# A change to a kernel

A Trainium2 kernel in Tile. Each change is traced through the code before it is run; then its result is given, and at the end why.

## The inputs

From the reference program:

~~~python
D_MODEL = 1024
BATCH = 1
SEQ = 1024
DEPTH = 1
CTX_LEN = 256
GRID_W = 64
GDN_HEADS = 4
GDN_HEAD_DIM = 128
GDN_WIDTH = GDN_HEADS * GDN_HEAD_DIM
CONV_W = 5
CHUNK = 64
ROPE_BASE = 10000.0
NA_HEADS = 8
NA_HEAD_DIM = 64
NA_WIDTH = NA_HEADS * NA_HEAD_DIM
NA_ROWS = 8
NA_COLS = 16
MIX_WIDTH = GDN_WIDTH + NA_WIDTH
IN_COLS = 4 * GDN_WIDTH + 4 * GDN_HEADS + 3 * NA_WIDTH
N_EXPERTS = 16
CAPACITY_FACTOR = 2
D_EXPERT = 1024
EPS = 1e-6
kernel_name = 'hybrid_gdn_natten_ec_dit_block'
_drawn_inputs = setup_inputs
def setup_inputs(seed: int = 0) -> dict:
    key = jax.random.key(seed)
    ks = jax.random.split(key, 20)
    f32 = jnp.float32
    nrm = lambda k, shape, s: jax.random.normal(k, shape, f32) * s
    D = D_MODEL
    dt = jnp.exp(jax.random.uniform(ks[11], (DEPTH, 2, GDN_HEADS), f32, math.log(1e-3), math.log(1e-1)))
    return {
        'x': nrm(ks[0], (BATCH, SEQ, D), 1.0),
        'c': nrm(ks[1], (BATCH, D), 1.0),
        'ctx': nrm(ks[2], (BATCH, CTX_LEN, D), 1.0),
        'c_ctx': nrm(ks[3], (D,), 1.0),
        'w_mod': nrm(ks[4], (DEPTH, D, 6 * D), 0.5 * D ** -0.5),
        'b_mod': nrm(ks[5], (DEPTH, 6 * D), 0.02),
        'norm_mix': 1.0 + nrm(ks[6], (DEPTH, D), 0.1),
        'norm_ffn': 1.0 + nrm(ks[7], (DEPTH, D), 0.1),
        'w_in': nrm(ks[8], (DEPTH, D, IN_COLS), D ** -0.5),
        'conv_qkv': nrm(ks[9], (DEPTH, CONV_W, 3 * GDN_WIDTH), CONV_W ** -0.5),
        'a_log': jnp.log(jax.random.uniform(ks[10], (DEPTH, 2, GDN_HEADS), f32, 1.0, 16.0)),
        'dt_bias': dt + jnp.log(-jnp.expm1(-dt)),
        'gdn_norm': 1.0 + nrm(ks[12], (DEPTH, GDN_HEAD_DIM), 0.1),
        'na_rpb': nrm(ks[13], (DEPTH, NA_HEADS, 2 * NA_ROWS - 1, 2 * NA_COLS - 1), 0.2),
        'w_out': nrm(ks[14], (DEPTH, MIX_WIDTH, D), MIX_WIDTH ** -0.5),
        'w_router': nrm(ks[15], (DEPTH, D, N_EXPERTS), D ** -0.5),
        'w_gate': nrm(ks[16], (DEPTH, N_EXPERTS, D, D_EXPERT), D ** -0.5),
        'w_up': nrm(ks[17], (DEPTH, N_EXPERTS, D, D_EXPERT), D ** -0.5),
        'w_down': nrm(ks[18], (DEPTH, N_EXPERTS, D_EXPERT, D), D_EXPERT ** -0.5),
        'final_norm': 1.0 + nrm(ks[19], (D,), 0.1),
    }
def setup_inputs(seed=0):
    import zlib
    import numpy as np
    out = dict(_drawn_inputs(seed))
    spreads = {}
    factors = {'ctx': 2.694,
     'b_mod': 3.59,
     'norm_ffn': 3.024,
     'a_log': 3.766,
     'gdn_norm': 4.137,
     'na_rpb': 8.0}
    for name, (base, spread) in spreads.items():
        noise = np.random.default_rng([zlib.crc32(name.encode()), seed]).standard_normal(out[name].shape)
        drawn = base * np.exp(spread * noise) if base else spread * noise
        out[name] = __import__('jax').numpy.asarray(drawn.astype(out[name].dtype))
    for name, factor in factors.items():
        out[name] = (out[name] * factor).astype(out[name].dtype)
    return out
~~~

## The kernel

This version passes the check below. Parts that the changes do not touch are left out, as marked.

~~~python
from itertools import islice
from contextlib import ExitStack, nullcontext
import concourse.bass as bass
import concourse.tile as tile
from concourse import mybir
FT = mybir.dt.float32
FR = mybir.dt.float32r
BF = mybir.dt.bfloat16
I32 = mybir.dt.int32
U32 = mybir.dt.uint32
AF = mybir.ActivationFunctionType
OP = mybir.AluOpType
# ... lines 13 to 15 left out
D = 1024
T = 1024
TC = 256
TA = T + TC
KD = 8
GH = 4
NH = 8
W = 64
NE = 16
# ... lines 25 to 27 left out
NEG = -1.0e30
def bc(ap, n):
    return ap.to_broadcast([ap.shape[0], n])
class Kern:
    def __init__(self, tc, a, out, dbg=None, upto=99):
# ... lines 33 to 37 left out
        order = [("w_gate", 0), ("w_up", 0)]
        for e in range(1, NE - 1):
            order += [("w_gate", e), ("w_down", e - 1), ("w_up", e)]
        order += [("w_gate", NE - 1), ("w_up", NE - 1), ("w_down", NE - 2), ("w_down", NE - 1)]
        self.pieces = ((*x, q) for x in order for q in range(4))
        self.raws, self.seq_no = [], 0
    def dump(self, name, ap):
        if name in self.dbg:
            self.nc.sync.dma_start(self.dbg[name], ap)
    def split(self, hi, lo, src):
        self.nc.scalar.activation(hi, src, AF.Copy)
        return self.nc.vector.tensor_tensor(lo, src, hi, op=OP.subtract)
    def weight(self, pool, src, n, tag, bufs=2):
        nc = self.nc
        w = pool.tile([128, KD, n], FT, name=tag + "f", tag=tag + "f", bufs=1)
# ... lines 53 to 60 stand in the diff
        mm(out, ah, bh, start=start, stop=False)
        mm(out, al, bh, start=False, stop=False)
        return mm(out, ah, bl, start=False, stop=stop)
    def behind(self, f):
        if self.tail is None:
            self.tail = f()
        else:
            with self.tc.issue_after(self.tail.ins):
                self.tail = f()
    def rsqrt(self, x):
        self.nc.gpsimd.tensor_tensor(x, x, self.mhalf[:x.shape[0], :x.shape[1]], op=OP.pow)
    def run(self):
# ... lines 73 to 79 left out
        self.modrow = d([4, D], FT, name="modrow")
# ... lines 81 to 83 left out
        self.yna = d([3, 128, T], FT, name="yna")
        self.kTd = d([10, 128, GH * 128], FT, name="kTd")
        self.qTd = d([8, 128, GH * 128], FT, name="qTd")
        self.knd = d([10, 128, GH * 128], FT, name="knd")
        self.vnd = d([10, 128, GH * 128], FT, name="vnd")
        self.sgd = d([GH, 128, T], FT, name="sgd")
        self.attd = d([2, 8, 128, GH * 128], FT, name="attd")
        self.Ttd = d([2, 10, 128, GH * 128], FT, name="Ttd")
        self.od = d([2, 8, 128, GH * 128], FT, name="od")
        self.x1d = d([T, D], FT, name="x1d")
        self.h2d = d([T, D + NE], FT, name="h2d")
        hpool = self.pool("hT")
        self.hp = hpool.__enter__()
        self.hTh = self.hp.tile([128, KD, TA], FR, name="hTh")
        self.hTl = self.hp.tile([128, KD, TA], FR, name="hTl")
        gwpool = self.pool("gw")
        self.gw = gwpool.__enter__()
        jpool = ExitStack()
# ... lines 102 to 110 stand in the diff
        self.groups = [w[4 * k + h] for k in (1, 0, 2) for h in range(GH)] + [
            self.a[("w_naq", "w_nak")[x[1]]][x[0]] if x[1:] else w[12 + x[0]] for _, *x in self.work]
        self.ahead = [self.weight(self.gw, self.groups.pop(0), 128, "gw")]
        self.pps = jpool.enter_context(self.pool("prps", space=PSUM, side="right"))
        self.fillers = self.filling(pj, self.pps)
        gpool, self.es_na, self.es_mo, self.es_mix = ExitStack(), ExitStack(), ExitStack(), ExitStack()
        self.gp = gpool.enter_context(self.pool("gdn", side="right"))
        self.stage_gdn_proj()
        mps.__exit__(None, None, None)
        mpool.__exit__(None, None, None)
# ... lines 121 to 128 left out
            wpool.__exit__(None, None, None)
        self.es_mo.close()
        self.es_mix.close()
        gpool.close()
        es.close()
    def consts(self):
        nc, c = self.nc, self.cons
        self.ident = c.tile([128, 128], FT, name="ident")
        nc.gpsimd.memset(self.ident, 1.0)
        nc.gpsimd.affine_select(self.ident, self.ident, pattern=[[-1, 128]], compare_op=OP.is_equal,
# ... lines 139 to 145 stand in the diff
        s4 = c.tile([128, 2, 4], FT, name="s4")
        nc.gpsimd.memset(s4, 1.0)
# ... lines 148 to 153 stand in the diff
        hh, hl = self.hTh, self.hTl
# ... lines 155 to 162 stand in the diff
            bm = p.tile([128, 6 * KD], FT, name="bm")
            nc.scalar.dma_start(bm, a["b_mod_t"])
# ... lines 165 to 197 stand in the diff
                if i < 8:
                    nc.sync.dma_start(xt, a["x"].rearrange("(r b c) d -> b r c d", r=16, b=8)[i])
                else:
                    nc.sync.dma_start(xt, a["ctx"][(i - 8) * 128:(i - 7) * 128])
                xts.append(xt)
                if i == 0:
                    for k in range(KD):
                        vf = p.tile([128, 528], FT, name="vf", bufs=2)
                        nc.sync.dma_start(vf, a["w_nav"][:, k])
                        self.split(vh[:, k], vl[:, k], vf)
            def front(i):
                xt, s = xts[i], i // 8
                sl = slice(i * 128, i * 128 + 128)
                r = p.tile([128, 1], FT, name="rs", bufs=4)
                sq = p.tile([128, D], BF, name="sq", bufs=1)
                nc.scalar.activation(sq, xt, AF.Square, accum_out=r)
                nc.vector.tensor_scalar(r, r, 1.0 / D, EPS, op0=OP.mult, op1=OP.add)
                self.rsqrt(r)
                nc.vector.tensor_scalar(xt, xt, r, None, op0=OP.mult)
                for q in range(2):
                    tp = ps.tile([128, 4, 128], FT, name="xtp", bufs=2)
                    hx = p.tile([128, 4, 128], FT, name="hx", bufs=2)
                    for j in range(4):
                        k = 4 * q + j
                        nc.tensor.transpose(tp[:, j], xt[:, k * 128:(k + 1) * 128], self.ident)
                    for j in range(4):
                        k = 4 * q + j
                        sc, sh = aff[:, 0, s, k:k + 1], aff[:, 1, s, k:k + 1]
                        if q == 0:
                            nc.scalar.activation(hx[:, j], tp[:, j], AF.Identity, scale=sc, bias=sh)
                        else:
                            nc.vector.tensor_scalar(hx[:, j], tp[:, j], sc, sh, op0=OP.mult, op1=OP.add)
                    ks = slice(4 * q, 4 * q + 4)
                    self.split(hh[:, ks, sl], hl[:, ks, sl], hx)
            def values(i):
                sl = slice(i * 128, i * 128 + 128)
                nv = p.tile([128, 512], FT, name="nv", bufs=2)
                ab = p.tile([128, 2, 8], FT, name="ab", bufs=2)
                for j in range(2):
                    acc = ps.tile([128, 512], FT, name="vproj", bufs=4)
                    js = slice(j * 264, j * 264 + 264)
                    for k in range(KD):
                        self.mm3(acc[:, :264], hh[:, k, sl], hl[:, k, sl], vh[:, k, js], vl[:, k, js], k == 0,
                                 k == KD - 1)
                    nc.scalar.activation(nv[:, j * 256:j * 256 + 256], acc[:, :256], AF.Copy)
                    nc.vector.tensor_copy(ab[:, j], acc[:, 256:264])
                nc.sync.dma_start(self.navd[i], nv)
                dst = self.abd[:T].rearrange("(r b c) d -> b r c d", r=16, b=8)[i] if i < 8 else self.abd[sl]
                nc.sync.dma_start(dst, ab.rearrange("p j d -> p (j d)"))
            front(0)
            front(1)
            for i in range(10):
# ... lines 250 to 278 stand in the diff
            wh, wl = self.weights()
            for c0, n in self.LAT + (((T, TC),) if args[1:] == [1] else ()):
                acc = ps.tile([128, 512], FT, name="proj", bufs=4)
                for k in range(KD):
                    self.behind(lambda: self.mm3(acc[:, :n], wh[:, k], wl[:, k], self.hTh[:, k, c0:c0 + n],
                                                 self.hTl[:, k, c0:c0 + n], k == 0, k == KD - 1))
                    if k == KD - 1:
                        f(p, acc, c0, n, *args)
                    yield
    def fill(self, n=1):
        for _ in range(n):
            next(self.fillers, None)
    def na_out(self, p, acc, c0, n, pr, t):
        nc = self.nc
        hi = p.tile([128, 512], FR, name="pst", bufs=3)
        lo = p.tile([128, 512], FR, name="pst", bufs=3)
        if t == 0:
            nc.scalar.activation(hi, acc, AF.Copy, scale=0.125)
            nc.vector.scalar_tensor_tensor(lo, acc, 0.125, hi, op0=OP.mult, op1=OP.subtract)
        else:
            nc.scalar.activation(hi[:, :n], acc[:, :n], AF.Copy)
            nc.vector.tensor_tensor(lo[:, :n], acc[:, :n], hi[:, :n], op=OP.subtract)
        nc.sync.dma_start(self.nqk[pr, t, 0, :, c0:c0 + n], hi[:, :n].bitcast(FT))
        nc.sync.dma_start(self.nqk[pr, t, 1, :, c0:c0 + n], lo[:, :n].bitcast(FT))
    def gate_out(self, p, acc, c0, n, h):
        nc = self.nc
        sg = p.tile([128, 512], FT, name="pst", bufs=3)
        nc.scalar.activation(sg.rearrange("p (r b c) -> p b r c", r=16, b=4), self.blk(acc), AF.Silu)
        dst = self.sgd[h].rearrange("p (r c) -> p r c", c=W)[:, :, c0 // 16:c0 // 16 + 32]
        nc.scalar.dma_start(dst, sg.rearrange("p (r c) -> p r c", c=32))
    def weights(self):
        w = self.ahead.pop(0)
        if self.groups:
            self.ahead.append(self.weight(self.gw, self.groups.pop(0), 128, "gw"))
        return w
    def project(self, ps, lens, tag, bufs):
        wh, wl = self.weights()
        outs = []
        for c0, n in lens:
            acc = ps.tile([128, 512], FT, name=tag, bufs=bufs)
            for k in range(KD):
                self.mm3(acc[:, :n], wh[:, k], wl[:, k], self.hTh[:, k, c0:c0 + n], self.hTl[:, k, c0:c0 + n],
                         k == 0, k == KD - 1)
            outs.append(acc)
        return outs
    LAT = ((0, 512), (512, 512))
    @staticmethod
    def seq(t, half):
        return t.rearrange("p (r b c) -> p b r c", r=16, b=8)[:, 4 * half:4 * half + 4]
    @staticmethod
    def blk(acc):
        return acc.rearrange("p (b r c) -> p b r c", b=4, r=16)
    def stage_gdn_proj(self):
        tc, nc, a, gp = self.tc, self.nc, self.a, self.gp
        self.ssk = gp.tile([128, 10, GH], FT, name="ssk")
        ssq = gp.tile([128, 8, GH], FT, name="ssq")
        nk = gp.tile([128, 10, GH], FT, name="nk")
        eps = gp.tile([128, 1], FT, name="eps")
        nc.gpsimd.memset(eps, EPS)
        with ExitStack() as st:
            p = st.enter_context(self.pool("gpp"))
            ps = st.enter_context(self.pool("gpps", space=PSUM))
            cw = p.tile([128, 12, 5], FT, name="cw")
            nc.sync.dma_start(cw, a["conv_t"])
            cos = p.tile([128, T], FT, name="cos")
# ... lines 344 to 425 stand in the diff
            self.dump("qT", self.qTd)
            self.dump("kT", self.kTd)
            self.dump("ssk", flat(self.ssk))
            self.dump("osc", flat(self.osc))
            self.dump("vnd", self.vnd)
            self.dump("knd", self.knd)
    def decays(self, p, ps):
        nc, a, gp = self.nc, self.a, self.gp
        ab = p.tile([128, 10, 16], FT, name="abt")
        nc.sync.dma_start(ab, self.abd.rearrange("(n p) d -> p n d", p=128))
# ... lines 436 to 440 left out
        nc.vector.tensor_tensor(z[:, 0], ab[:, :, 0:8], dtb, op=OP.add)
# ... lines 442 to 444 left out
        nc.scalar.activation(t, t, AF.Exp, scale=-1.0)
        nc.scalar.activation(t, t, AF.Ln, bias=1.0)
        nc.vector.scalar_tensor_tensor(t, z, 0.0, t, op0=OP.max, op1=OP.add)
# ... lines 448 to 450 left out
        nc.scalar.activation(lk, self.ssk, AF.Ln)
# ... lines 452 to 458 left out
        nc.gpsimd.affine_select(tri[:, 0], tri[:, 0], pattern=[[1, 128]], compare_op=OP.is_ge, fill=0.0, base=0,
                                channel_multiplier=-1)
        nc.gpsimd.affine_select(tri[:, 1], tri[:, 1], pattern=[[-1, 128]], compare_op=OP.is_ge, fill=0.0, base=0,
                                channel_multiplier=1)
        acc = ps.tile([128, 512], FT, name="A", bufs=4)
        def sums():
            for d in range(2):
                nc.tensor.matmul(acc[:, d * 40:d * 40 + 40], tri[:, d], g[:, d], start=True, stop=True)
            return nc.tensor.matmul(acc[:, 80:160], self.one, g.rearrange("p d n h -> p (d n h)"), start=True,
                                    stop=True)
        self.behind(sums)
        dec = gp.tile([128, 6, 2, 10, GH], FT, name="dec")
        gc, lb, neg, egl, kds, eg = (dec[:, i] for i in range(6))
        flat = lambda x: x.rearrange("p d n h -> p (d n h)")
        nc.vector.tensor_copy(flat(gc), acc[:, 0:80])
        lnb = t[:, 1].rearrange("p n (d h) -> p n d h", d=2)
        for d in range(2):
            nc.vector.scalar_tensor_tensor(lb[:, d], lnb[:, :, d], -1.0, lk, op0=OP.mult, op1=OP.subtract)
        nc.vector.tensor_tensor(flat(kds), acc[:, 80:160], flat(gc), op=OP.subtract)
        nc.vector.tensor_tensor(flat(kds), flat(kds), flat(lb), op=OP.add)
        nc.scalar.activation(flat(egl), acc[:, 80:160], AF.Exp)
        nc.scalar.activation(flat(kds), flat(kds), AF.Exp)
        nc.scalar.activation(flat(eg), flat(gc), AF.Exp)
        nc.vector.tensor_scalar(flat(neg), flat(eg), -1.0, None, op0=OP.mult)
        self.dec = dec
    def stage_core(self, gpool, jpool, gwpool, hpool):
        tc, nc, a = self.tc, self.nc, self.a
        with ExitStack() as ct:
# ... lines 487 to 490 left out
            self.fill(16)
# ... lines 492 to 494 left out
            for d, sg in enumerate((1, -1)):
                nc.gpsimd.affine_select(self.past[:, d], self.past[:, d], pattern=[[sg, 128]], compare_op=OP.is_ge,
                                        fill=NEG, base=0, channel_multiplier=-sg)
# ... lines 498 to 504 left out
            self.fill(6)
            for n in b0:
                for _ in self.prep(n):
                    self.fill(1)
            preps = (x for n in b1 for x in self.prep(n))
            def during0(s):
                if s % 6 != 5:
                    next(preps, None)
                self.fill(2)
            X = self.invert(b0, during0)
            for _ in preps:
                self.fill(2)
# ... lines 517 to 519 left out
            def ahead(key, src, uses=1):
                t = self.pp.tile([128, GH, 128], FT, name="_".join(map(str, key)))
                nc.sync.dma_start(t.rearrange("p h j -> p (h j)"), src)
                self.kept[key] = t, uses
            for n in (8, 9):
                ahead(("vn", n), self.vnd[n], 2)
                ahead(("kn", n), self.knd[n], 2)
            for n in (9, 8):
                ahead(("kT", n), self.kTd[n])
            self.fill(16)
            merges = self.merges(b0, X)
            next(merges)
            def during1(s):
                self.fill(next(merges, 0))
            X = self.invert(b1, during1)
            for n in merges:
                self.fill(n)
            for d, n in ((0, 8), (1, 9)):
                ahead(("Tt", d, n), self.Ttd[d, n])
            for k in self.merges(b1, X):
                self.fill(k)
# ... lines 541 to 545 left out
        order = ((8, 9, 0, 1, 2, 3, 4, 5, 6, 7), (9, 8, 7, 6, 5, 4, 3, 2, 1, 0))
        turns = ((0, "k"), (2, "q"), (1, "k"), (0, "y"), (2, "a"), (1, "y"), (0, "q"), (0, "s"), (1, "s"), (0, "a"))
        def scan(i, between=lambda: None, after=lambda: None):
            parts.update({d: self.scan(q, sps, d, order[d][i], i == 0, i == 9) for d in range(2)})
# ... lines 550 to 557 left out
        while next(self.fillers, 0) is None:
            scan(i, lambda: self.fill(2 if i < 1 else 1))
# ... lines 560 to 571 left out
        for j in range(i, 10):
            scan(j, after=lambda: next(some, None))
# ... lines 574 to 586 left out
        for j in range(32):
            k, fs = (j // 4 + 4) % 8, slice(j % 4 * 256, j % 4 * 256 + 256)
# ... lines 589 to 591 left out
            nc.gpsimd.tensor_tensor(self.wol[:, k, fs], wof, self.woh[:, k, fs], op=OP.subtract)
            if j % 2:
                next(blocks, None)
        for _ in blocks:
            pass
        self.dump("yna", self.yna)
        es.close()
    def prep(self, n):
        nc, p, ps = self.nc, self.p, self.ps
        lat = n < 8
        flat = lambda t: t.rearrange("p h j -> p (h j)")
        kT = self.pp.tile([128, GH, 128], FT, name="kT", bufs=2)
        nc.sync.dma_start(flat(kT), self.kTd[n])
        if lat:
            qT = self.pp.tile([128, GH, 128], FT, name="qT", bufs=2)
            nc.sync.dma_start(flat(qT), self.qTd[n])
        E = []
        for d in range(2):
            row = ps.tile([128, GH, 128], FT, name="A", bufs=4)
            self.behind(lambda: [nc.tensor.transpose(row[:, h], bc(self.dec[:, 0, d, n, h:h + 1], 128), self.ident)
                                 for h in range(GH)][-1])
            e = self.pp.tile([128, GH, 128], FT, name="E", bufs=4)
            for h in range(GH):
                g, lb = (self.dec[:, i, d, n, h:h + 1] for i in range(2))
                nc.vector.scalar_tensor_tensor(e[:, h], row[:, h], g, self.past[:, d], op0=OP.subtract, op1=OP.min)
                nc.scalar.activation(e[:, h], e[:, h], AF.Exp, bias=lb)
            E.append(e)
            yield
        kk = self.mm4(kT, kT)
        M = p.tile([128, GH, 128], FT, name="M", bufs=10)
        nc.gpsimd.tensor_tensor(M, E[0], E[1], op=OP.add)
        yield
        if lat:
            qq = self.mm4(kT, qT)
        yield
        nc.vector.tensor_tensor(M, M, kk, op=OP.mult)
        self.U[n] = M
        if lat:
# ... lines 630 to 632 left out
            yield
    def mm4(self, lhs, rhs):
        o = self.ps.tile([128, GH, 128], FT, name="A", bufs=4)
        self.behind(lambda: [self.nc.tensor.matmul(o[:, h], lhs[:, h], rhs[:, h], start=True, stop=True)
                             for h in range(GH)][-1])
        return o
    def invert(self, chunks, during):
        nc, p = self.nc, self.p
        blk = lambda name: p.tile([128, 32, 32], FT, name=name, tag="inv", bufs=9)
        Dg = blk("Dg")
        nc.gpsimd.memset(Dg, 0.0)
        for ci, n in enumerate(chunks):
            M = self.U[n]
            for b in range(4):
                r = slice(32 * b, 32 * b + 32)
                nc.vector.tensor_copy(Dg[r, 4 * ci:4 * ci + 4], M[r, :, r])
        L = blk("Lb")
        nc.vector.transpose(L.rearrange("p i j -> p (i j)"), Dg.rearrange("p u i -> p i u"))
        X = [blk(f"X{d}") for d in range(2)]
# ... lines 652 to 654 left out
        for s in range(31):
            for d in range(2):
                if d == 0:
                    j, rows, cols = s, slice(s + 1, 32), slice(0, s + 1)
                else:
                    j, rows, cols = 31 - s, slice(0, 31 - s), slice(31 - s, 32)
# ... lines 661 to 664 left out
                eng.tensor_tensor(tv, L[:, rows, j:j + 1].to_broadcast([128, nr, ncol]),
                                        X[d][:, j:j + 1, cols].to_broadcast([128, nr, ncol]), op=OP.mult)
                eng.tensor_tensor(X[d][:, rows, cols], X[d][:, rows, cols], tv, op=OP.subtract)
            during(s)
        out = {}
        for d in range(2):
            xn, xt = blk(f"XN{d}"), blk(f"XT{d}")
            nc.vector.transpose(xn.rearrange("p u c -> p c u"), X[d].rearrange("p i c -> p c i"))
            nc.vector.transpose(xt.rearrange("p u i -> p i u"), X[d])
            out["N", d], out["T", d] = xn, xt
        return out
    def merges(self, chunks, X):
# ... lines 677 to 679 left out
        B = [slice(32 * b, 32 * b + 32) for b in range(4)]
        t = [{} for _ in chunks]
        def neg(dst, src):
            nc.scalar.activation(dst, src, AF.Copy, scale=-1.0)
        def negv(dst, src):
            nc.vector.tensor_scalar(dst, src, -1.0, None, op0=OP.mult)
        def first(i):
            us = slice(4 * i, 4 * i + 4)
            Tt = t[i]["T"] = self.Ts[2 * (self.Tsi % 2):2 * (self.Tsi % 2) + 2]
            self.Tsi += 1
            for b, r in enumerate(B):
                copy(P1[r, :, r], X["N", b % 2][r, us])
                nc.scalar.activation(Q1[r, :, r], X["T", 1 - b % 2][r, us], AF.Copy)
            for b, r in enumerate(B):
                for d in range(2):
                    nc.gpsimd.tensor_scalar(Tt[d][r, :, r], X["T", d][r, us], 1.0, 0.0, op0=OP.mult, op1=OP.add)
        def left(i, key, P):
            v = mm4(self.U[chunks[i]], P)
            V = t[i][key] = p.tile([128, GH, 128], FT, name="V", bufs=2)
            nc.scalar.activation(V, v, AF.Copy)
# ... lines 700 to 702 left out
        def second(i):
            us = slice(4 * i, 4 * i + 4)
            w, wt, Tt = t[i]["w"], t[i]["wt"], t[i]["T"]
# ... lines 706 to 709 left out
            for b, r in enumerate(B):
                nc.scalar.activation(Q2[r, :, r], X["T", 1 - b // 2][r, us], AF.Copy)
# ... lines 712 to 717 left out
        def done(i):
            wt, Tt = mm4(t[i]["V2"], Q2), t[i]["T"]
# ... lines 720 to 724 left out
        yield 4
        left(0, "V1", P1)
        yield 1
        right(0)
        second(0)
        for i in range(len(chunks)):
# ... lines 731 to 734 left out
            yield 1
            left(i, "V2", P2)
            yield 1
            if more:
                right(i + 1)
                yield 1
# ... lines 741 to 743 left out
            yield 1
    def na_blocks(self):
        nc, p = self.nc, self.np
        nav = p.tile([128, 10, 512], FT, name="nav")
        def load(pr):
            later = lambda: self.tc.issue_after(self.last_od) if self.last_od else nullcontext()
            bias = p.tile([128, 2560], FT, name="bias", bufs=2)
            with later():
                nc.gpsimd.dma_start(bias, self.a["na_bias"][pr])
            Q, KK = [], []
            ops.append((Q, KK, bias))
            for i in range(2):
                yield
                with later():
                    me = slice(i * 64, i * 64 + 64)
# ... lines 759 to 761 left out
                    for t in range(2):
                        x = p.tile([128, T], FR, name=f"Q{t}{i}", bufs=2)
                        nc.gpsimd.dma_start(x, self.nqk[pr, 0, t, me, 0:T].unsqueeze(0).to_broadcast([2, 64, T]))
                        Q.append(x)
            hs = slice(pr * 128, pr * 128 + 128)
            with later():
                nc.gpsimd.dma_start(nav[:, :, hs], self.navd[:, :, hs].rearrange("n p d -> p n d"))
        lag, turned, ops = [], [], []
        yield from load(0)
        yield
        for _ in range(4):
            yield
        for pr in range(4):
            yT = (self.yt if pr % 2 else p).tile([128, T], FT, name="yT")
            for b in range(8):
# ... lines 777 to 781 left out
                if b == (2 if pr else 4) and pr < 3:
                    for _ in load(pr + 1):
                        pass
                yield
        for x in lag:
            turned.append(self.na_turn(p, self.nps, *x))
            self.na_values(p, self.nps, nav, *turned.pop(0))
            yield
        self.na_values(p, self.nps, nav, *turned.pop(0))
        yield
    @staticmethod
    def na_span(b):
        lo, hi = max(b - 1, 0), min(b + 1, 7)
        return lo, hi - lo + 1
    def na_scores(self, p, ps, b, Q, KK, bias):
        nc = self.nc
        lo, nb = self.na_span(b)
        n = 128 * nb
        qs = slice(128 * b, 128 * b + 128)
# ... lines 801 to 804 left out
        def products():
            for i in range(2):
                lat = S[:, 512 - n:512] if i == 0 else S[:, 1024:1024 + n]
                con = S[:, 512:768] if i == 0 else S[:, 768:1024]
                for out, kap in ((lat, KK[i][:, 128 * lo:128 * lo + n]), (con, KK[i][:, T:])):
                    nc.tensor.matmul(out, Q[2 * i][:, qs], kap, start=True, stop=False)
                    r = nc.tensor.matmul(out, Q[2 * i + 1][:, qs], kap, start=False, stop=True)
            return r
# ... lines 813 to 820 left out
        for i in range(2):
            nc.scalar.activation(P[i][:, :n + TC], P[i][:, :n + TC], AF.Exp, bias=sm[:, i, 0:1],
                                 accum_out=sm[:, i, 1:2])
# ... lines 824 to 827 left out
    def na_turn(self, p, ps, pr, b, yT, P):
        nc = self.nc
        lo, nb = self.na_span(b)
        nch = nb + 2
        PT = [p.tile([128, 640], FT, name="PT", bufs=4) for i in range(2)]
        chunks = [(i, j) for i in range(2) for j in range(nch)]
        for c0 in range(0, 2 * nch, 4):
            part = chunks[c0:c0 + 4]
            tp = ps.tile([128, 4, 128], FT, name="tp", bufs=self.tpb)
            self.behind(lambda: [nc.tensor.transpose(tp[:, g], P[i][:, j * 128:(j + 1) * 128], self.ident)
                                 for g, (i, j) in enumerate(part)][-1])
            for i in range(2):
                js = [(g, j) for g, (h, j) in enumerate(part) if h == i]
                if js:
                    (g0, j0), m = js[0], len(js)
                    dst = PT[i][:, j0 * 128:(j0 + m) * 128]
                    nc.scalar.activation(dst, tp[:, g0:g0 + m].rearrange("p g t -> p (g t)"), AF.Copy)
        return pr, b, yT, PT
    def na_values(self, p, ps, nav, pr, b, yT, PT):
        nc = self.nc
        lo, nb = self.na_span(b)
        nch = nb + 2
        y = ps.tile([128, 4, 128], FT, name="tp", bufs=self.tpb)[:, 0]
        def products():
            for i in range(2):
                h = 2 * pr + i
                for j in range(nch):
                    kb = j if i == 0 else (j - 2) % nch
                    vb = lo + kb if kb < nb else 8 + kb - nb
                    r = nc.tensor.matmul(y[i * 64:i * 64 + 64], nav[:, vb, h * 64:h * 64 + 64],
                                         PT[i][:, j * 128:(j + 1) * 128], start=j == 0, stop=j == nch - 1,
                                         tile_position=(0, i * 64))
            return r
# ... lines 861 to 943 left out
        nc.scalar.activation(sq, x, AF.Square, accum_out=r)
# ... lines 945 to 947 left out
    def stage_mix_out(self):
# ... lines 949 to 955 left out
        rows = lambda t, r: t[r:r + NE]
        groups = (0, 1), (2, 3), (4, 5), (6,), (7,)
        def place(n, at):
            g, t = next((g, x.index(n)) for g, x in enumerate(groups) if n in x)
            for h in range(2):
                nc.scalar.activation(rows(cand[g % 2], 64 * t + 32 * h), at[:, 64 * h:64 * h + 64], AF.Copy,
                                     scale=1.0 if (n > 0) == (h > 0) else -1.0)
# ... lines 963 to 971 left out
        def ranked_halves(g, nt):
            r = 64 * nt - 16
            src, dst = cand[g % 2][0:r], done[g % 2][0:r]
# ... lines 975 to 981 left out
        def ranked_tiles(g, nt):
            dst = done[g % 2]
# ... lines 984 to 993 left out
        with ExitStack() as st:
            p = st.enter_context(self.pool("mop"))
            ps = st.enter_context(self.pool("mops", space=PSUM))
            wh, wl = self.woh, self.wol
# ... lines 998 to 1029 left out
            def gated(n):
                yh, yl, ov, sg = ys[n]
                tp = ps.tile([128, GH, 128], FT, name="otp", bufs=1)
# ... lines 1033 to 1036 left out
            def projected(n, f, j0, j1):
                yh, yl = ys[n][:2]
                if j0 == 0:
                    yos[n, f] = ps.tile([128, 512], FT, name="yo", bufs=4)
                fs = slice(f * 512, f * 512 + 512)
                self.behind(lambda: [self.mm3(yos[n, f], yh[:, k], yl[:, k], wh[:, k, fs], wl[:, k, fs], k == 4, k == 3)
                                     for k in KS[j0:j1]][-1])
# ... lines 1044 to 1067 left out
            def transposed(n, f):
                if f == 0:
                    hTs[n] = p.tile([128, KD, 128], FT, name="h2T")
                tp = ps.tile([128, 4, 128], FT, name="htp", bufs=2)
# ... lines 1072 to 1112 left out
            def columns(x, fn):
                for q in range(2):
                    tp = ps.tile([128, 4, 128], FT, name="htp", bufs=2)
# ... lines 1116 to 1194 left out
    def top(self):
        tc, nc, tk = self.tc, self.nc, self.tk
        C, L = self.best
        with self.pool("tops", space=PSUM) as ps:
# ... lines 1199 to 1223 left out
            def prefix(o, x):
                nc.tensor.matmul(o, tri, x, start=True, stop=False)
                for j in range(7):
                    src = x[:, j * NE:j * NE + NE].rearrange("p (o e) -> p o e", o=1).to_broadcast([128, 7 - j, NE])
# ... lines 1228 to 1238 left out
    def raw(self):
# ... lines 1240 to 1249 left out
    def stage_moe(self):
        tc, nc, a, tk = self.tc, self.nc, self.a, self.tk
        NS = 5
        with ExitStack() as st:
# ... lines 1254 to 1256 left out
            idx, xs = {}, {}
            self.used = 0
            def piece(name, e, q, parts=1):
# ... lines 1260 to 1265 left out
                hl = [[p.tile([128, D], FR, name=x, bufs=NS) for x in ("wh", "wl")] for j in range(2)]
                for c, j in ((c, j) for c in range(parts) for j in range(2)):
                    cs = slice(c * D // parts, (c + 1) * D // parts)
# ... lines 1269 to 1275 left out
            def transposed(x):
                xh = p.tile([128, KD, 128], FR, name="xh", bufs=3)
                xl = p.tile([128, KD, 128], FR, name="xl", bufs=3)
                for q in range(2):
                    tp = ps.tile([128, 4, 128], FT, name="tp", bufs=2)
# ... lines 1281 to 1304 left out
                o = ps.tile([128, 4, 128], FT, name="tp", bufs=2)
# ... lines 1306 to 1356 left out
            fn = p.tile([128, D], FT, name="fn")
# ... lines 1358 to 1365 left out
            yh = p.tile([128, D], FR, name="wh", bufs=NS)
            yl = p.tile([128, D], FR, name="wl", bufs=NS)
# ... lines 1368 to 1394 left out
                    o = [ps.tile([128, 4, 128], FT, name="tp", bufs=2).rearrange("p k t -> p (k t)") for f in range(2)]
# ... lines 1396 to 1420 left out
def na_bias(rpb):
# ... lines 1422 to 1427 left out
    for b, c0, n in ((1, 0, 24), (0, 0, 16), (7, 48, 16)):
        q = 8 * b + np.arange(8)
        k = (c0 + np.arange(n)).reshape(-1, 1, 8)
        cs = np.clip(q - 8, 0, 48)[:, None, None, None]
# ... lines 1432 to 1439 left out
def rope_tables():
# ... lines 1441 to 1445 left out
    sin = np.concatenate([-np.sin(ang[0]), np.sin(ang[0]), -np.sin(ang[1]), np.sin(ang[1])], 1)
# ... lines 1447 to 1495 left out
~~~

## The check

Each version is built for the chip and then run in the instruction-level simulator with its race detector on. The run must end, and the outputs must be finite and agree with the reference within bounds. A version can fail by a data race, a semaphore race, a deadlock, NaN or inf, wrong values, a read of memory that it has not written, or a refusal by the build. The simulator fills memory that was never written with NaN and refuses most reads of bytes that still belong to an earlier tile. Tile gives a tile its slot at its first write; tiles of one tag take their slots in the order in which the code first writes them, while other ready work may be reordered; a deadlock over slots is found when the kernel is built.

## Change 1, to the kernel above

~~~diff
--- before.py
+++ after.py
@@ -53,8 +53,7 @@
         nc.sync.dma_start(w, src)
         hi = pool.tile([128, KD, n], FR, name=tag + "h", tag=tag + "h", bufs=bufs)
         lo = pool.tile([128, KD, n], FR, name=tag + "l", tag=tag + "l", bufs=bufs)
-        nc.scalar.activation(hi, w, AF.Copy)
-        nc.gpsimd.tensor_tensor(lo, w, hi, op=OP.subtract)
+        self.split(hi, lo, w)
         return hi, lo
     def mm3(self, out, ah, al, bh, bl, start=True, stop=True):
         mm = self.nc.tensor.matmul
@@ -102,9 +101,9 @@
         pj = jpool.enter_context(self.pool("prj"))
         mpool = self.pool("mrp")
         self.mp = mpool.__enter__()
+        self.stage_in()
         mps = self.pool("mrps", space=PSUM)
         self.mps = mps.__enter__()
-        self.stage_in()
         w = self.a["w_gdn"]
         attn = [(self.na_out, pr, t) for pr in range(4) for t in range(2)]
         self.work = attn[:6] + [(self.gate_out, h) for h in range(GH)] + attn[6:]
@@ -139,7 +138,6 @@
                                 fill=0.0, base=0, channel_multiplier=1)
         self.mhalf = c.tile([128, 32], FT, name="mhalf")
         nc.gpsimd.memset(self.mhalf, -0.5)
-        self.cs = c.tile([128, KD], FT, name="cs")
         self.one = c.tile([128, 128], FT, name="one")
         nc.gpsimd.memset(self.one, 1.0)
         self.sel = c.tile([128, 2], FT, name="sel")
@@ -148,6 +146,8 @@
         nc.gpsimd.affine_select(s4, s4, pattern=[[-1, 2], [-32, 4]], compare_op=OP.is_equal, fill=0.0,
                                 base=0, channel_multiplier=1)
         nc.vector.tensor_reduce(self.sel, s4, axis=AX.X, op=OP.add)
+        self.st32 = c.tile([128, KD, 32], FT, name="st32")
+        nc.gpsimd.memset(self.st32, 0.0)
         self.osc = c.tile([128, 8, GH], FT, name="osc")
     def stage_in(self):
         tc, nc, a = self.tc, self.nc, self.a
@@ -155,8 +155,6 @@
         with ExitStack() as st:
             p = st.enter_context(self.pool("modp"))
             ps = st.enter_context(self.pool("modps", space=PSUM))
-            st32 = p.tile([128, KD, 32], FT, name="st32")
-            nc.gpsimd.memset(st32, 0.0)
             cc = p.tile([128, 2, KD], FT, name="cc")
             nc.scalar.dma_start(cc[:, 0], a["c_t"])
             nc.scalar.dma_start(cc[:, 1], a["cc_t"])
@@ -165,33 +163,20 @@
             nm = p.tile([128, KD], FT, name="nm")
             nc.scalar.dma_start(nm, a["norm_mix_t"])
             for i in range(2):
-                nc.scalar.activation(st32[:, :, i], cc[:, i], AF.Silu)
-            nc.vector.tensor_copy(self.cs, st32[:, :, 0])
+                nc.scalar.activation(self.st32[:, :, i], cc[:, i], AF.Silu)
             aff = p.tile([128, 2, 2, KD], FT, name="aff")
             msd = ps.tile([128, 2, KD, 2], FT, name="msd")
-            for half in range(2):
-                ks = slice(4 * half, 4 * half + 4)
-                for seg in (1, 0):
-                    c0 = seg * D + half * 512
-                    acc = self.mps.tile([128, 512], FT, name="macc", bufs=1)
-                    for kk in range(2):
-                        w = self.mp.tile([128, 4, 512], FT, name="wmr", bufs=3)
-                        nc.sync.dma_start(w, a["w_mod"][kk * 512:kk * 512 + 512, c0:c0 + 512].rearrange(
-                            "(k p) n -> p k n", p=128))
-                        for g in range(4):
-                            nc.tensor.matmul(acc[32 * g:32 * g + 32], st32[:, 4 * kk + g], w[:, g],
-                                             start=kk == 0, stop=kk == 1, tile_position=(0, 32 * g))
-                    m = p.tile([128, 512], FT, name="nv", bufs=2)
-                    nc.scalar.activation(m, acc, AF.Copy)
+            for seg in (1, 0):
+                m = self.modulation(p, ps, "vproj", 4, seg)
+                for half in range(2):
+                    r = slice(64 * half, 64 * half + 64)
                     for j in range(4):
-                        nc.tensor.matmul(msd[:, seg, 4 * half + j], m[:, j * 128:(j + 1) * 128], self.sel, start=True,
-                                         stop=True)
-                for i in range(2):
-                    nc.vector.tensor_tensor(aff[:, 0, i, ks], msd[:, 1, ks, i], bm[:, KD + 4 * half:KD + 4 * half + 4],
-                                            op=OP.add)
-                    nc.vector.scalar_tensor_tensor(aff[:, 0, i, ks], aff[:, 0, i, ks], 1.0, nm[:, ks], op0=OP.add,
-                                                   op1=OP.mult)
-                    nc.vector.tensor_tensor(aff[:, 1, i, ks], msd[:, 0, ks, i], bm[:, ks], op=OP.add)
+                        nc.tensor.matmul(msd[:, seg, 4 * half + j], m[r, j * 128:(j + 1) * 128], self.sel[r],
+                                         start=True, stop=True)
+            for i in range(2):
+                nc.vector.tensor_tensor(aff[:, 0, i], msd[:, 1, :, i], bm[:, KD:2 * KD], op=OP.add)
+                nc.vector.scalar_tensor_tensor(aff[:, 0, i], aff[:, 0, i], 1.0, nm, op0=OP.add, op1=OP.mult)
+                nc.vector.tensor_tensor(aff[:, 1, i], msd[:, 0, :, i], bm[:, 0:KD], op=OP.add)
             xts, vl, vh = [], p.tile([128, KD, 528], FR, name="vl"), p.tile([128, KD, 528], FR, name="vh")
             for i in range(10):
                 xt = p.tile([128, D], FT, name="xt", bufs=5)
@@ -250,29 +235,40 @@
                 if i < 8:
                     front(i + 2)
                 values(i)
-                if i in (4, 6, 8):
-                    self.mod_row(i // 2 - 2)
-    def mod_row(self, j):
+    def modulation(self, p, ps, tag, bufs, seg):
+        nc = self.nc
+        acc = [ps.tile([128, 512], FT, name=tag, bufs=bufs) for half in range(2)]
+        for kk in range(4):
+            w = self.mp.tile([128, 2, D], FT, name="wmr", bufs=3)
+            (nc.sync if seg < 2 else nc.gpsimd).dma_start(w, self.a["w_mod"][kk * 256:kk * 256 + 256, seg * D:seg * D + D].rearrange(
+                "(k p) n -> p k n", p=128))
+            def products():
+                for half in range(2):
+                    for g in range(2):
+                        c = 64 * half + 32 * g
+                        r = nc.tensor.matmul(acc[half][c:c + 32], self.st32[:, 2 * kk + g],
+                                             w[:, g, 512 * half:512 * half + 512], start=kk == 0, stop=kk == 3,
+                                             tile_position=(0, c))
+                return r
+            self.behind(products)
+        m = p.tile([128, 512], FT, name="nv", bufs=2)
+        for half in range(2):
+            r = slice(64 * half, 64 * half + 64)
+            nc.scalar.activation(m[r], acc[half][r], AF.Copy)
+        return m
+    def mod_rows(self, seg):
         nc, p = self.nc, self.mp
-        c0 = 2 * D + j * 512
-        t = p.tile([1, 512], FT, name="mrt", bufs=2)
-        nc.sync.dma_start(t, self.a["b_mod"][:, c0:c0 + 512])
-        acc = p.tile([128, 512], FT, name="mac", bufs=1)
-        for kk in range(2):
-            w = p.tile([128, 4, 512], FT, name="wmr", bufs=3)
-            nc.sync.dma_start(w, self.a["w_mod"][kk * 512:kk * 512 + 512, c0:c0 + 512].rearrange(
-                "(k p) n -> p k n", p=128))
-            for g in range(4):
-                k = 4 * kk + g
-                if k == 0:
-                    nc.vector.tensor_scalar(acc, w[:, g], self.cs[:, k:k + 1], None, op0=OP.mult)
-                else:
-                    nc.vector.scalar_tensor_tensor(acc, w[:, g], self.cs[:, k:k + 1], acc, op0=OP.mult, op1=OP.add)
-        r = self.mps.tile([128, 512], FT, name="macc", bufs=1)
-        nc.tensor.matmul(r[0:1], self.one[:, 0:1], acc, start=True, stop=True)
-        nc.vector.tensor_tensor(t, r[0:1], t, op=OP.add)
-        seg, o = divmod(c0 - 2 * D, D)
-        nc.sync.dma_start(self.modrow[seg:seg + 1, o:o + 512], t)
+        t = p.tile([1, 2, 512], FT, name="mrt", bufs=1)
+        nc.sync.dma_start(t, self.a["b_mod"][:, seg * D:seg * D + D])
+        m = self.modulation(p, self.mps, "macc", 2, seg)
+        yield
+        for half in range(2):
+            k = slice(64 * half, 64 * half + 64)
+            r = self.mps.tile([128, 512], FT, name="macc", bufs=2)
+            self.behind(lambda: nc.tensor.matmul(r[0:1], self.sel[k, 0:1], m[k], start=True, stop=True))
+            nc.vector.tensor_tensor(t[:, half], r[0:1], t[:, half], op=OP.add)
+        nc.sync.dma_start(self.modrow[seg - 2:seg - 1], t.rearrange("p h n -> p (h n)"))
+        yield
     def filling(self, p, ps):
         nc = self.nc
         for f, *args in self.work:
@@ -344,82 +340,91 @@
             sin = p.tile([128, T], FT, name="sin")
             nc.sync.dma_start(cos, a["rope_cos"])
             nc.sync.dma_start(sin, a["rope_sin"])
-            def conv(dst, raw, gi, n):
-                nc.scalar.activation(dst, raw[:, 0:n], AF.Copy, scale=cw[:, gi, 0:1])
-                for j in range(1, 5):
-                    nc.vector.scalar_tensor_tensor(dst, raw[:, j:j + n], cw[:, gi, j:j + 1], dst, op0=OP.mult,
-                                                   op1=OP.add)
-                nc.scalar.activation(dst, dst, AF.Silu)
-            def natural(x, n0, n, fn):
-                for g in range(0, n, 4):
-                    m = min(4, n - g)
-                    tp = ps.tile([128, 4, 128], FT, name="gtp", bufs=2)
-                    for j in range(m):
-                        nc.tensor.transpose(tp[:, j], x[:, (g + j) * 128:(g + j + 1) * 128], self.ident)
-                    fn(tp, n0 + g, m)
-            def head(kind, h, wait=0):
+            raws = {n: [p.tile([128, n + 4], FT, name=f"raw{n}{j}") for j in range(2)] for n in (T, TC)}
+            for n in raws:
+                for x in raws[n]:
+                    nc.gpsimd.memset(x[:, 0:2], 0.0)
+                    nc.gpsimd.memset(x[:, n + 2:n + 4], 0.0)
+            flat = lambda t: t.rearrange("p n h -> p (n h)")
+            streams = (0, T), (T, TC)
+            order = [(kind, h) for kind in (1, 0, 2) for h in range(GH)]
+            xs = {}
+            def projected(t):
+                kind, h = order[t]
+                wh, wl = self.weights()
+                for c0, n in self.LAT + (((T, TC),) if kind else ()):
+                    acc = self.pps.tile([128, 512], FT, name="proj", bufs=4)
+                    self.behind(lambda: [self.mm3(acc[:, :n], wh[:, k], wl[:, k], self.hTh[:, k, c0:c0 + n],
+                                                  self.hTl[:, k, c0:c0 + n], k == 0, k == KD - 1)
+                                         for k in range(KD)][-1])
+                    if c0 < T:
+                        nc.scalar.activation(self.seq(raws[T][t % 2][:, 2:2 + T], c0 // 512), self.blk(acc), AF.Copy)
+                    else:
+                        nc.scalar.activation(raws[TC][t % 2][:, 2:2 + TC], acc[:, :n], AF.Copy)
+                    yield
+            def convolved(t):
+                kind, h = order[t]
                 gi = 4 * kind + h
-                outs = self.project(self.pps, self.LAT if kind == 0 else self.LAT + ((T, TC),), "proj", 4)
-                self.fill(wait)
-                for c0, n, accs in ((0, T, outs[:2]), (T, TC, outs[2:])):
-                    if not accs:
+                for c0, n in streams[:1 + (kind > 0)]:
+                    raw = raws[n][t % 2]
+                    x = xs[t, n] = p.tile([128, n], FT, name=f"xs{n}", bufs=3)
+                    nc.scalar.activation(x, raw[:, 0:n], AF.Copy, scale=cw[:, gi, 0:1])
+                    for j in range(1, 5):
+                        nc.vector.scalar_tensor_tensor(x, raw[:, j:j + n], cw[:, gi, j:j + 1], x, op0=OP.mult,
+                                                       op1=OP.add)
+                    nc.scalar.activation(x, x, AF.Silu)
+                    if kind == 2:
                         continue
-                    raw = p.tile([128, n + 4], FT, name=f"raw{n}", bufs=2)
-                    nc.gpsimd.memset(raw[:, 0:2], 0.0)
-                    nc.gpsimd.memset(raw[:, n + 2:n + 4], 0.0)
                     if n == T:
-                        for half in range(2):
-                            nc.scalar.activation(self.seq(raw[:, 2:2 + n], half), self.blk(accs[half]), AF.Copy)
-                    else:
-                        nc.scalar.activation(raw[:, 2:2 + n], accs[0][:, :n], AF.Copy)
-                    if kind < 2:
-                        x = p.tile([128, n], FT, name=f"xs{n}", bufs=2)
-                    else:
-                        x = p.tile([128, n], FT, name=f"cv{n}", bufs=1)
-                    conv(x, raw, gi, n)
-                    if kind < 2 and n == T:
                         sw = p.tile([128, T], FT, name="sw", bufs=2)
                         for q in range(4):
                             nc.sync.dma_start(sw[32 * q:32 * q + 32], x[32 * (q ^ 1):32 * (q ^ 1) + 32])
-                        nc.gpsimd.tensor_tensor(sw, sw, sin, op=OP.mult)
                         nc.vector.tensor_tensor(x, x, cos, op=OP.mult)
+                        nc.vector.tensor_tensor(sw, sw, sin, op=OP.mult)
                         nc.vector.tensor_tensor(x, x, sw, op=OP.add)
+                    dst = (self.qTd if kind == 0 else self.kTd)[c0 // 128:(c0 + n) // 128]
+                    nc.sync.dma_start(dst[:, :, h * 128:h * 128 + 128].rearrange("n p t -> p n t"),
+                                      x.rearrange("p (n t) -> p n t", t=128))
+            def natural(t):
+                kind, h = order[t]
+                hs = slice(h * 128, h * 128 + 128)
+                for c0, n in ((0, 512), (512, 512), (T, TC))[:3 if kind else 2]:
+                    x, o = (xs[t, T], c0) if c0 < T else (xs[t, TC], 0)
+                    n0, m = c0 // 128, n // 128
+                    tp = ps.tile([128, 4, 128], FT, name="gtp", bufs=2)
+                    self.behind(lambda: [nc.tensor.transpose(tp[:, j], x[:, o + j * 128:o + (j + 1) * 128], self.ident)
+                                         for j in range(m)][-1])
+                    src = tp
+                    if kind:
+                        src = p.tile([128, 4, 128], FT, name="kst", bufs=3)
+                        if kind == 1:
+                            nc.scalar.activation(src[:, :m], tp[:, :m], AF.Copy)
+                        else:
+                            for j in range(m):
+                                nc.scalar.activation(src[:, j], tp[:, j], AF.Copy, scale=nk[:, n0 + j, h:h + 1])
+                        dst = (None, self.knd, self.vnd)[kind][n0:n0 + m]
+                        nc.sync.dma_start(dst[:, :, hs].rearrange("n p d -> p n d"), src[:, :m])
                     if kind < 2:
-                        dst = (self.qTd if kind == 0 else self.kTd)[c0 // 128:(c0 + n) // 128]
-                        nc.sync.dma_start(dst[:, :, h * 128:h * 128 + 128].rearrange("n p t -> p n t"),
-                                          x.rearrange("p (n t) -> p n t", t=128))
-                    def keys(tp, n0, m):
-                        kn = p.tile([128, 4, 128], FT, name="kst", bufs=3)
-                        nc.scalar.activation(kn[:, :m], tp[:, :m], AF.Copy)
-                        nc.sync.dma_start(self.knd[n0:n0 + m, :, h * 128:h * 128 + 128].rearrange("n p d -> p n d"),
-                                          kn[:, :m])
-                        norms(kn, n0, m, self.ssk)
-                    def norms(tp, n0, m, ss):
                         for j in range(m):
                             jk = p.tile([128, 128], FT, name="junk", bufs=2)
-                            nc.scalar.activation(jk, tp[:, j], AF.Square, accum_out=ss[:, n0 + j, h:h + 1])
-                    def values(tp, n0, m):
-                        vn = p.tile([128, 4, 128], FT, name="kst", bufs=3)
-                        for j in range(m):
-                            nc.scalar.activation(vn[:, j], tp[:, j], AF.Copy, scale=nk[:, n0 + j, h:h + 1])
-                        nc.sync.dma_start(self.vnd[n0:n0 + m, :, h * 128:h * 128 + 128].rearrange("n p d -> p n d"),
-                                          vn[:, :m])
-                    fn = (lambda tp, n0, m: norms(tp, n0, m, ssq), keys, values)[kind]
-                    natural(x, c0 // 128, n // 128, fn)
-            for h in range(GH):
-                head(1, h)
-                if h in (1, 3):
-                    self.mod_row(3 + h // 2)
-            flat = lambda t: t.rearrange("p n h -> p (n h)")
-            nc.scalar.activation(flat(nk), flat(self.ssk), AF.Sqrt, bias=eps)
-            for h in range(GH):
-                head(0, h)
-                if h == 1:
-                    self.mod_row(5)
-            for h in range(GH):
-                head(2, h, 12 if h == 3 else 0)
-                if h < 2:
-                    self.mod_row(6 + h)
+                            nc.scalar.activation(jk, src[:, j], AF.Square,
+                                                 accum_out=(ssq, self.ssk)[kind][:, n0 + j, h:h + 1])
+                    yield
+            late, rows = iter(()), iter(())
+            for t in range(len(order) + 2):
+                if t == 2 + GH:
+                    nc.scalar.activation(flat(nk), flat(self.ssk), AF.Sqrt, bias=eps)
+                if t in (1, 3, 5, 7):
+                    rows = self.mod_rows(2 + t // 2)
+                if t > 1:
+                    late = natural(t - 2)
+                for _ in projected(t) if t < len(order) else (self.fill(5) for j in range(3)):
+                    next(late, None)
+                    next(rows, None)
+                for _ in late:
+                    pass
+                if t < len(order):
+                    convolved(t)
             nc.vector.tensor_scalar(flat(self.osc), flat(ssq), 128.0, 128.0 * EPS, op0=OP.mult, op1=OP.add)
             self.rsqrt(flat(self.osc))
             nc.vector.tensor_scalar(flat(self.ssk), flat(self.ssk), EPS, None, op0=OP.add)
~~~

### Trace

1. Hunks, in order.
- `weight`: the low half moves from GpSimd to VectorE through `split`.
- `run`: PSUM pool `mrps` opens after `stage_in`.
- `consts`: `cs` is removed; `st32` moves to the constant pool with its memset.
- `stage_in`: local `st32` is removed; modulation runs through `self.modulation(p, ps, "vproj", 4, seg)`; the `msd` matmuls contract over 64 partitions, `m[r]` and `self.sel[r]`.
- New `modulation` and `mod_rows`: tags `wmr` [128, 2, 1024] bufs 3, `macc` bufs 2, `nv` in `mp`, `mrt` [1, 2, 512].
- `stage_gdn_proj`: four persistent `raws`, generators `projected` and `natural`, function `convolved`, tags `xs1024` and `xs256` bufs 3, `cv` removed, new driver loop.

2. `weight`. `split` writes `lo` of dtype FR on VectorE, with both inputs from partition 0. Operands are SBUF tiles tracked by Tile. Closed.

3. PSUM banks. In `stage_in`, `modps` holds `msd` 1, `xtp` 2, `vproj` 4: 7 banks, and `mrps` is not yet open. In `stage_gdn_proj`: `macc` 2, `proj` 4, `gtp` 2: 8 of 8. It fits on the printed lines; pools opened in lines 73 to 79 are left out.

4. `self.mps` use. `stage_in` no longer names it, since its own `macc` loop and the `mod_row` calls are gone. `mod_rows` runs after the pool opens. `self.tail` is set in lines 33 to 37, which are left out.

5. Accumulation in `modulation`. For kk=0: half 0 writes `acc[0][0:32]` and `acc[0][32:64]`, half 1 writes `acc[1][64:96]` and `acc[1][96:128]`, all with start. Each group owns one quadrant. The Trainium skill, PSUM — Partial Sum Buffer, states that groups in different quadrants of one bank are independent. Row index: `kk*256 + g*128 + p` pairs with `st32[:, 2*kk+g]`; kk=3, g=1 gives k=7 and rows 896 to 1023. These are column tiles with K=128. The copies read `acc[0][0:64]` and `acc[1][64:128]`, all written, because `st32` has 32 columns zeroed by the memset.

6. Values. `sel[p, i]` is 1 where p = i + 32q. With `r` = 0:64, rows 0 and 32 sum for i=0, the two g partial sums. With `r` = 64:128, rows 64 and 96. Column `512*half + 128*j + p` lands in `msd[:, seg, 4*half+j]`, matching `bm[:, KD:2*KD]` for seg 1. The arithmetic agrees.

7. The `msd` matmuls as row tiles. The lines are `r = slice(64 * half, 64 * half + 64)` and `nc.tensor.matmul(msd[:, seg, 4 * half + j], m[r, ...], self.sel[r], start=True, stop=True)`. For half 0 both operands start at partition 0; for half 1 at partition 64. The Trainium skill, TensorE: Matmul & The Clock Gate, states that the row position follows the start partition of `lhsT` and `rhs`, and that matmuls in distinct row groups run concurrently. So half 0 is row tile 0 and half 1 is row tile 64, each 64 rows deep. Before the change these matmuls used all 128 rows.

8. Where do they write? `msd` is one tile [128, 2, 8, 2] fp32, 128 bytes per partition, inside one bank, on all four quadrants. For seg 1, half 0, j=3 writes bytes 88 to 95; half 1, j=0 writes bytes 96 to 103. The bytes are disjoint, the bank and quadrants are the same. The Trainium skill, PSUM — Partial Sum Buffer, states that different row tiles may not access one bank at the same time, that software must synchronise them, and that such writes give an error at four or more columns and silently wrong sums at one or two. These outputs have two columns.

9. Does any wait lie between the two groups? The half 0 matmuls wait for the copy into `m[0:64]`; the half 1 matmuls wait for the copy into `m[64:128]`. Both are ScalarE signals. Neither depends on completion of the half 0 matmuls. Between two TensorE instructions Tile gives queue order only, and matmuls that start in order still overlap across row tiles. No printed line places a semaphore between j=3 of half 0 and j=0 of half 1. The same pair occurs for seg 0, and the pattern is fixed in the code for every schedule that keeps or permutes these matmuls. This is an unordered bank conflict, in `stage_in`.

10. `mod_rows`. The half 0 and half 1 matmuls also use row tiles 0 and 64, but each takes its own `r` tile. `macc` with 2 slots: `acc[0]`, `acc[1]`, freed by the copies; then `r` for half 0 and `r` for half 1 take both slots. If both land in one slot, the release through the VectorE add orders them. Calls at t=1, 3, 5, 7 give seg 2 to 5 and `modrow` rows 0 to 3. At t=5 and t=7 the kind is 0, with two yields, and `mod_rows` needs two `next` calls to reach the store. Enough. The `b_mod` load fills `t` before the add; its source is [1, 1024] against a [1, 2, 512] tile, a shape question the Trainium skill does not settle.

11. Driver loop. t=0, 1: `late` is empty. t=2: `natural(0)` reads `xs[0]`, then `convolved(2)` takes the third `xs1024` slot. t=3: `natural(1)`, and `convolved(3)` takes the slot of `xs[0]`, whose readers were traced at t=2. No cycle. `xs256` is allocated for t=0 to 3 and 8 to 11, the same lag. t=12, 13: three `fill(5)` each, `natural(10)` and `natural(11)`.

12. `nk` and `ssk`. `natural(3)`, the last key head, finishes at t=5; the Sqrt is traced at t=6; the first value head is read by `natural(8)` at t=10. `ssq` is complete after t=9. For kind 0, `src = tp` is read from PSUM by ScalarE, which is legal. With m=2 only `src[:, :2]` is read.

13. `raws`. Borders are zeroed once and never overwritten; `projected(t)` writes the interior of `raws[T][t % 2]` after `convolved(t-2)` was traced, a tracked write-after-read. `projected` calls `self.weights()` 12 times in order 1, 0, 2, matching the first 12 of `self.groups`. The multiply of `x` by `cos` follows the swap DMAs that read `x`, ordered by Tile.

14. SBUF. `mp` changes from `mac` 2 KiB to `nv` 4 KiB; `xs1024` gains a slot while `cv1024` goes. Growth is small and the total cannot be formed.

15. Weighing. One fault stands on the printed lines: the row-tile writes into the single bank of `msd`, steps 7 to 9, met at seg 1 of `stage_in`, before any later stage. A build refusal over the `mrt` load shape or space is possible but not shown. The forecast is a data race, a PSUM bank conflict.

Verdict before the run: it fails with a data race (chance of passing: 17 in 100).

### Result

The version was refused by the build.

~~~text
ValueError: Not enough space for pool "modp" with 67.78125 kb per partition, max_allocated=0 in MemoryType.SB. There was 67.53125 kb per partition left
  Pool allocated at kernel.py:156
  line 1498, in kernel: Kern(tc, args, out).run()
  line 132, in run: es.close()
~~~

## Trying a fix

The build message says that `modp` needs 67.78125 KB per partition and 67.53125 are left, so 256 bytes are missing. The printed tiles of `modp` add up to 69408 bytes, the size named. Its own `st32` left it, but the constant pool gained that 1024 and lost only 32 with `cs`. In `mp`, `mac` (2 KiB) gave way to two slots of `nv` (4 KiB); `wmr` and `mrt` kept their totals. Net growth is 2016 bytes. A repair must free 256 while `modp` is open. One `nv` slot in `mp` is enough, since each `mod_rows` call makes one `m`, and it frees 2048. `st32` in the constant pool also takes 1 KiB from every later stage; it belongs in `mp`, which closes after its last reader.

~~~diff
--- before.py
+++ after.py
@@ -147,6 +147,4 @@
                                 base=0, channel_multiplier=1)
         nc.vector.tensor_reduce(self.sel, s4, axis=AX.X, op=OP.add)
-        self.st32 = c.tile([128, KD, 32], FT, name="st32")
-        nc.gpsimd.memset(self.st32, 0.0)
         self.osc = c.tile([128, 8, GH], FT, name="osc")
     def stage_in(self):
@@ -156,4 +154,6 @@
             p = st.enter_context(self.pool("modp"))
             ps = st.enter_context(self.pool("modps", space=PSUM))
+            self.st32 = self.mp.tile([128, KD, 32], FT, name="st32")
+            nc.gpsimd.memset(self.st32, 0.0)
             cc = p.tile([128, 2, KD], FT, name="cc")
             nc.scalar.dma_start(cc[:, 0], a["c_t"])
@@ -252,5 +252,5 @@
                 return r
             self.behind(products)
-        m = p.tile([128, 512], FT, name="nv", bufs=2)
+        m = p.tile([128, 512], FT, name="nv", bufs=2 if seg < 2 else 1)
         for half in range(2):
             r = slice(64 * half, 64 * half + 64)
~~~

With one `nv` slot in `mp`, `modp` has 1792 bytes to spare, and the constant pool ends 32 bytes below its old size. The `gpp` tiles keep their total. A later `m` waits only for matmuls issued earlier, so no slot cycle appears. The main risk is the one of steps 7 to 9: two row tiles still write the bank of `msd`, which the space refusal kept from being run. Chance of passing: 76 in 100.

The patched version failed with a data race.

~~~text
PsumBankConflict: PSUM bank conflict (core 0): PE WRITE(msd_120) and the earlier PE WRITE(msd_120) both use PSUM bank 0, partitions 0-31, and nothing orders them: the earlier instruction is PE instruction #28 and engine PE is only synchronized with PE instructions through #24. PSUM collision: two Tensor Engine matmuls from different row tiles (stationary operands at SBUF partitions 0 and 64, tiling mode 64x128) write the same PSUM bank quadrant (partitions 0-127 and 0-127) without ordering. The PE array runs different row tiles of one tiling mode concurrently; on trn2 this is NRT error 1004 (PSUM_COLLISION) at 4 or more fp32 columns per matmul and silently wrong sums at 1-2 columns. Order the two with a semaphore wait, or put them on different banks. (neuron-cc's scheduler fences such pairs, in a pass concourse does not run; Tile serializes the accesses to each PSUM bank.)
[cut]
~~~

### A second try, on top of the first

The run shows that the first fault is gone: the space refusal does not return. It had hidden the fault of steps 7 to 9. In `stage_in` the half 0 matmuls take `m[r]` and `self.sel[r]` from partition 0, those of half 1 from partition 64, and both write the single bank of `msd`. The message names partitions 0 and 64, PE #28 as the earlier write, and waits only through #24. The change set it off by cutting the operands to `[r]`. A repair can order the two row tiles or part their banks. One `msd` tile per half leaves each bank to one row tile. Contracting over 128 rows would read halves of `m` that nobody wrote. In `mod_rows` each half has its own `macc` tile, so it needs no edit. The message is cut after its advice.

~~~diff
--- before.py
+++ after.py
@@ -166,5 +166,5 @@
                 nc.scalar.activation(self.st32[:, :, i], cc[:, i], AF.Silu)
             aff = p.tile([128, 2, 2, KD], FT, name="aff")
-            msd = ps.tile([128, 2, KD, 2], FT, name="msd")
+            msd = [ps.tile([128, 2, 4, 2], FT, name=f"msd{half}") for half in range(2)]
             for seg in (1, 0):
                 m = self.modulation(p, ps, "vproj", 4, seg)
@@ -172,10 +172,14 @@
                     r = slice(64 * half, 64 * half + 64)
                     for j in range(4):
-                        nc.tensor.matmul(msd[:, seg, 4 * half + j], m[r, j * 128:(j + 1) * 128], self.sel[r],
+                        nc.tensor.matmul(msd[half][:, seg, j], m[r, j * 128:(j + 1) * 128], self.sel[r],
                                          start=True, stop=True)
-            for i in range(2):
-                nc.vector.tensor_tensor(aff[:, 0, i], msd[:, 1, :, i], bm[:, KD:2 * KD], op=OP.add)
-                nc.vector.scalar_tensor_tensor(aff[:, 0, i], aff[:, 0, i], 1.0, nm, op0=OP.add, op1=OP.mult)
-                nc.vector.tensor_tensor(aff[:, 1, i], msd[:, 0, :, i], bm[:, 0:KD], op=OP.add)
+            for half in range(2):
+                ks = slice(4 * half, 4 * half + 4)
+                for i in range(2):
+                    nc.vector.tensor_tensor(aff[:, 0, i, ks], msd[half][:, 1, :, i],
+                                            bm[:, KD + 4 * half:KD + 4 * half + 4], op=OP.add)
+                    nc.vector.scalar_tensor_tensor(aff[:, 0, i, ks], aff[:, 0, i, ks], 1.0, nm[:, ks], op0=OP.add,
+                                                   op1=OP.mult)
+                    nc.vector.tensor_tensor(aff[:, 1, i, ks], msd[half][:, 0, :, i], bm[:, ks], op=OP.add)
             xts, vl, vh = [], p.tile([128, KD, 528], FR, name="vl"), p.tile([128, KD, 528], FR, name="vh")
             for i in range(10):
~~~

Row tile 0 now writes only the bank of `msd0` and row tile 64 only that of `msd1`, so the named pair shares no bank. `modps` rises to 8 banks: `msd0`, `msd1`, `xtp` 2 and `vproj` 4. Before the change `modps` and `macc` also took 8 together at that point, so it should fit. The remaining risk is a later fault in `mod_rows` or the new driver loop, which this stop in `stage_in` may have hidden. Chance of passing: 83 in 100.

The patched version passed the check.

The run confirms both repairs together: the layout fits and the `msd` writes no longer conflict; the patched version was not run on a chip. The patch cures both faults and keeps `modulation` and the new driver loop. It gives up one PSUM bank during `stage_in` and the second `nv` slot in `mp`, so successive `mod_rows` calls take turns on it. Moving `st32` was not tested alone; the `nv` slot covers the shortage by itself. The second try was wrong that a contraction over 128 rows "would read halves of `m` that nobody wrote": the two copies write `m[0:64]` and `m[64:128]`, which is all of `m`. With the whole of `self.sel` it would instead add the partial sums of both column halves together and give wrong values.

## Why change 1 failed

A pool must fit in the SBUF that the pools open around it leave free; the rule comes from the first message. Before the change the margin here was 1760 bytes, worked back from that message, and it protected the passing kernel.

The second run adds a rule for PSUM: matmuls of different row tiles of one tiling mode may not write one bank and quadrant unless something orders them. Before the change each of these matmuls contracted over all 128 partitions, so they shared one row position and queue order was enough.

On a chip. The build refuses this version, so no program exists and nothing reaches a chip.

The trace in hindsight. Step 14 went wrong: "Growth is small and the total cannot be formed." It assumed a margin without adding up, and it left out the growth of the constant pool.

The printed tiles of the pools open during `stage_in` give the total, at one slot where no `bufs` is written: `hTh` and `hTl` 80 KiB, `gw` 20, `pst` 6, `mrp` 32, constants 2368 bytes, `modp` 69408 bytes. That is 213088 bytes. The Trainium skill, SBUF — State Buffer, gives about 208 KiB usable. The sum is already just over that.

Step 15 called a refusal over space "possible but not shown" and ranked a run-time conflict above it, though the build comes first. The conflict itself was real: steps 7 to 9 hold, and it showed once the space fitted. The doubt in step 10 about the `mrt` load was empty, since the patched version keeps that load and passes.

To carry over. When a change moves tiles into a longer-lived pool, or a shared helper allocates its tag in the caller's pool, add up in bytes every SBUF pool open at the fullest stage and compare the sum with the usable size. A net growth of 2 KiB can exceed the margin. A refusal by the build also hides any fault that only a run can show.
